# A change to a kernel

A Trainium2 kernel in raw Bass. Each change is traced through the code before it is run; then its result is given, and at the end why.

## The inputs

From the reference program:

~~~python
D_MODEL = 1024
BATCH = 1
SEQ = 256
DEPTH = 1
EPS = 1e-6
D_FF = 2816
MLA_HEADS = 8
MLA_Q_RANK = 384
MLA_KV_RANK = 256
MLA_NOPE = 64
MLA_ROPE = 32
MLA_V = 64
MLA_THETA = 10000.0
MLA_WIDTH = MLA_HEADS * MLA_V
DIL_HEADS = 8
DIL_HEAD_DIM = 64
DIL_PATTERNS = ((128, 1), (512, 4), (2048, 16))
DIL_WIDTH = DIL_HEADS * DIL_HEAD_DIM
ROPE_THETA = 500000.0
ROPE_DIM = DIL_HEAD_DIM // 4
N_BRANCH = 2
Q_BLOCK = 128
NEG = -1e30
IN_SPLITS = (MLA_Q_RANK, MLA_KV_RANK, MLA_ROPE, DIL_WIDTH, DIL_WIDTH, DIL_WIDTH, N_BRANCH * D_MODEL)
IN_DIM = int(sum(IN_SPLITS))
GRID_W = 64
CTX_LEN = 256
CONV_W = 3
M_HEADS = 4
M_HEAD_DIM = 128
M_WIDTH = M_HEADS * M_HEAD_DIM
M_CHUNK = 64
A_HEADS = 4
A_SUB_DIM = 64
A_V_DIM = 2 * A_SUB_DIM
A_WIDTH = A_HEADS * A_V_DIM
ROPE_BASE = 10000.0
ROPE_FREQS = A_SUB_DIM // 4
S_HEADS = 8
S_HEAD_DIM = 64
S_WIDTH = S_HEADS * S_HEAD_DIM
S_GROUPS = 2
S_STATE = 128
S_CHUNK = 64
S_CONV_DIM = S_WIDTH + 2 * S_GROUPS * S_STATE
N_BRANCH_2 = 3
def setup_inputs(seed=0):
    out = dict(first_inputs(seed))
    for name, value in second_inputs(seed + 1).items():
        if name != "x":
            out[name + "_2"] = value
    return out
def setup_inputs(seed=0):
    import zlib
    import numpy as np
    out = dict(_drawn_inputs(seed))
    spreads = {}
    factors = {'ffn2_post_g': 3.69,
     'b_mod_2': 3.35,
     'norm1_g_2': 6.407,
     'norm2_g_2': 5.452,
     'm_conv_w_2': 3.408,
     'm_conv_b_2': 200.0,
     'm_igate_b_2': 200.0,
     'm_fgate_b_2': 2.906,
     'm_norm_g_2': 21.651,
     'a_qnorm_g_2': 8.0,
     'a_knorm_g_2': 8.0,
     'a_lambda_2': 8.0,
     'a_subln_g_2': 22.159,
     's_conv_b_2': 25.104,
     's_d_2': 200.0,
     's_norm_g_2': 8.0}
    for name, (base, spread) in spreads.items():
        noise = np.random.default_rng([zlib.crc32(name.encode()), seed]).standard_normal(out[name].shape)
        drawn = base * np.exp(spread * noise) if base else spread * noise
        out[name] = __import__('jax').numpy.asarray(drawn.astype(out[name].dtype))
    for name, factor in factors.items():
        out[name] = (out[name] * factor).astype(out[name].dtype)
    return out
~~~

## The kernel

This version passes the check below. Parts that the changes do not touch are left out, as marked.

~~~python
from contextlib import ExitStack
import numpy as np
import concourse.bass as bass
from concourse import mybir
F32 = mybir.dt.float32
F32R = mybir.dt.float32r
I32 = mybir.dt.int32
ALU = mybir.AluOpType
ACT = mybir.ActivationFunctionType
AX_X = mybir.AxisListType.X
P = 128
T = 256
TT = 2 * T
D = 1024
DC = D // P
FF = 2816
FC = FF // P
TILE = 1024
# ... lines 19 to 31 left out
def weight_order():
# ... lines 33 to 51 left out
    order.extend(("mk", "cols", n) for n in range(4))
    order.extend(("mq", "cols", n) for n in range(4))
    order.extend(("mv", "wide", n) for n in range(4))
    order.extend(("mo", "cols", n) for n in range(4))
# ... lines 56 to 61 left out
    order.extend(("aq", "cols", n) for n in range(4))
    order.extend(("ak", "cols", n) for n in range(4))
    order.extend(("av", "wide", n) for n in range(4))
# ... lines 65 to 71 left out
NT = len(ORDER)
AT = {(m, n): t for t, (m, _, n) in enumerate(ORDER)}
def columns(names):
    at, n = {}, 0
    for name, width in names:
        at[name] = n
        n += width
    return at, n
VEC, NVEC = columns([
    ("ffn1_pre", 8), ("ffn1_post", 8), ("mix_pre", 8), ("mix_post", 8), ("ffn2_pre", 8), ("ffn2_post", 8),
    ("bgate", 16), ("q_norm", 3), ("kv_norm", 2), ("norm1", 8), ("norm2", 8), ("bmod", 48),
    ("mconv", 24), ("mconv_b", 8), ("mnorm", 4), ("aqn", 1), ("akn", 1), ("subln", 1),
    ("sconv", 24), ("sconv_b", 8), ("sskip", 4), ("snorm", 4), ("fconv", 3 * 2 * FC),
    ("row_bias", 1), ("row_ibias", 1), ("row_alog", 1), ("cond", 16)])
CST, NCST = columns([
    ("ident", P), ("rot_dil", P), ("rot_att", P), ("cos_att", T), ("sin_att", T),
    ("freq", 2), ("dil_bias", 2 * T), ("sign", 1), ("reset", T), ("sel_k", 32), ("sel_kt", P), ("half", 2)])
ROW_F = (0, 32)
ROW_I = (16, 48)
ROW_DT = (64, 96)
def table_constants():
    c = np.zeros((P, NCST), np.float32)
    put = lambda name, a: c.__setitem__((slice(0, a.shape[0]), slice(CST[name], CST[name] + a.shape[1])), a)
    put("ident", np.eye(P, dtype=np.float32))
    r = np.zeros((P, P), np.float32)
    for base in (0, 64):
        for m in range(8):
            r[base + m + 8, base + m] = -1.0
            r[base + m, base + m + 8] = 1.0
    put("rot_dil", r)
    r = np.zeros((P, P), np.float32)
    for base in range(0, P, 32):
        for m in range(16):
            r[base + m + 16, base + m] = -1.0
            r[base + m, base + m + 16] = 1.0
    put("rot_att", r)
    grid_w, freqs = 64, 16
    inv = (np.float32(10000.0) ** (-np.arange(freqs, dtype=np.float32) / freqs)).astype(np.float32)
    t = np.arange(T)
    place = np.stack([t // grid_w, t % grid_w]).astype(np.float32)
    p = np.arange(P)
    ang = place[(p % 64) // 32][:, :] * inv[p % 16][:, None]
    put("cos_att", np.cos(ang).astype(np.float32))
    put("sin_att", np.sin(ang).astype(np.float32))
    f = np.zeros((P, 2), np.float32)
    inv_m = 1.0 / (10000.0 ** (np.arange(16) / 16.0))
    f[:, 0] = np.tile(inv_m, P // 16)
    inv_d = 1.0 / (500000.0 ** (np.arange(8) / 8.0))
    for base in (0, 64):
        f[base:base + 8, 1] = f[base + 8:base + 16, 1] = inv_d
    put("freq", f)
    i = np.arange(T)[:, None]
    j = np.arange(T)[None, :]
    count = (abs(i - j) <= 64) * 1.0 + ((i - j) % 4 == 0) * (abs(i - j) <= 256) + ((i - j) % 16 == 0)
    bias = np.where(count > 0, np.log(np.maximum(count, 1.0)), NEG).astype(np.float32)
    put("dil_bias", bias.reshape(2, P, T).transpose(1, 0, 2).reshape(P, 2 * T))
    s = np.ones((P, 1), np.float32)
    s[0:64] = -1.0
    put("sign", s)
    m = np.ones((P, T), np.float32)
    m[:96, 0::CHUNK] = 0.0
    m[96:, CHUNK - 1::CHUNK] = 0.0
    put("reset", m)
    k = np.zeros((P, 32), np.float32)
    k[0:64, 0] = k[64:, 1] = 1.0
    put("sel_k", k)
    k = np.zeros((P, P), np.float32)
    for n in range(4):
        k[32 * n, 0:64] = k[32 * n + 1, 64:] = 1.0
    put("sel_kt", k)
    h = np.zeros((P, 2), np.float32)
    h[0:64, 0] = h[64:, 1] = 1.0
    put("half", h)
    return c
def regions(names, start=0):
    at, n = {}, start
    for name, width in names:
        at[name] = (n, width)
        n += width
    return at, n
# ... lines 152 to 168 stand in the diff
    ("colr", 2048)], ARENA_2["xdt"][0])
PARTS, END_PARTS = regions([("ring_hi", RING * TILE), ("ring_lo", RING * TILE), ("u_lo", DC * T), ("u_hi", DC * T),
                            ("hidden_hi", 2 * T), ("hidden_lo", 2 * T), ("shifts", 208)], 0)
PART_STARTS = ({"ring_lo": 16, "u_hi": 112, "u_lo": 16, "hidden_hi": 112, "hidden_lo": 144},
               {"ring_lo": 16, "u_hi": 112, "u_lo": 80, "hidden_hi": 112, "hidden_lo": 144},
               {"ring_lo": 16, "u_hi": 112, "u_lo": 80, "hidden_hi": 112, "hidden_lo": 208})
assert SPLIT_AT + END_PARTS <= ARENA_1["tab"][0]
assert END_1 + DC * T <= END_2
assert 3 * HEADS * NOPE <= 2048 and 3 * HEADS * ROPE_D <= 1024
# ... lines 178 to 184 stand in the diff
assert COND_PLACES[0] + TILE <= ARENA_1["tab"][0]
COND_TURN = (5, 3)
COND_FROM = (5, 5 + DC * 5 + 3)
COND_DONE = tuple(a + DC * b for a, b in zip(COND_FROM, COND_TURN))
def tiles_between(a, b):
    return range(AT[a], AT[b] + 1)
SPLIT_TILES, SPLIT_PLACE = [], {}
for tiles, places in ((tiles_between(("cq", 0), ("dv", 3)), range(6)), (tiles_between(("g1", 0), ("g1", 15)), (5, 4)),
                      (tiles_between(("out1", 0), ("out1", 7)), (5, 4, 0, 1, 2, 3)),
                      (tiles_between(("rows", 0), ("sz", 3)), range(6)),
                      (tiles_between(("g2", 0), ("g2", 7)), (18, 19, 20)),
                      (tiles_between(("g2", 8), ("g2", 15)), (21, 18, 25, 21, 18, 22)),
                      (tiles_between(("aq", 0), ("av", 3)), (23, 22, 18)),
                      (tiles_between(("g2", 16), ("g2", 23)), (24, 25, 18)),
                      (tiles_between(("wm", 0), ("wat", 3)), range(12, 18)),
                      (tiles_between(("out2", 0), ("out2", 7)), (12, 13, 0, 1, 2, 3, 4, 5))):
    for i, t in enumerate(tiles):
        SPLIT_TILES.append(t)
        SPLIT_PLACE[t] = places[i % len(places)]
SPLIT_INDEX = {t: i for i, t in enumerate(SPLIT_TILES)}
SINGLE_PLACES = {18: ARENA_2["sg"][0] + 2048, 19: ARENA_2["xdt"][0] + 2048, 20: ARENA_2["xdt"][0] + 3072,
                 21: ARENA_2["mq"][0], 22: ARENA_2["mv"][0], 23: ARENA_2["mv"][0] + TILE,
                 24: HEADS_M, 25: ARENA_2["ys"][0]}
assert SINGLE_PLACES[18] + TILE <= ARENA_2["t0"][0]
INPUT_PARTS = {"mix_pre": 0, "merged1": DC, "ctx": 2 * DC, "norm1": 3 * DC, "merged2": 4 * DC}
LOWERS_2 = FC - 2
def gpsimd_lowers(j):
    return j >= 8 and j % 3 == 2
NORMS = ["ffn1_pre", "ffn1_post", "mix_pre", "q_norm", "kv_norm", "ctx", "mix_post", "ffn2_pre", "ffn2_post",
         "norm1", "norm2"]
NORM_AT = {name: i for i, name in enumerate(NORMS)}
SQUARES = {"q_norm": 3, "kv_norm": 2, "mix_post": 8, "norm2": 8}
DEFERRED = {"ffn1_post": ("ffn1_pre", D), "q_norm": ("mix_pre", Q_RANK), "kv_norm": ("mix_pre", KV_RANK),
            "ffn2_post": ("ffn2_pre", D)}
SQ_BASE = {name: sum(SQUARES.get(m, 4) for m in NORMS[:i]) for i, name in enumerate(NORMS)}
SCALED = ["ffn1_pre", "mix_pre", "ffn2_pre", "norm2"]
POSTS = ["ffn1_post", "mix_post", "ffn2_post"]
FFNS = ["1", "2", "3"]
BANKED = (["cq0", "cq1", "ckv1"]
          + [f"dq{n}" for n in range(4)] + ["kr", "dk0", "rdq0", "dk1", "rdq1", "rkr", "dk2", "dk3", "rdk0", "rdk1"]
          + [f"uq{n}" for n in range(4)] + ["uqr", "ruq"] + [f"uk{n}" for n in range(4)] + [f"g1_{n}" for n in range(16)]
          + [f"m1_{n}" for n in range(8)]
          + ["rows", "mk0"] + [f"mq{n}" for n in range(4)] + ["ish"]
          + [f"mo{n}" for n in range(4)] + [f"sx{n}" for n in range(4)] + [f"sb{n}" for n in range(2)]
          + [f"sc{n}" for n in range(2)] + [f"sz{n}" for n in range(4)] + [f"g2_{n}" for n in range(16)]
          + [f"aq{n}" for n in range(4)] + ["ak0", "raq0", "ak1", "raq1", "ak2", "rak0", "ak3", "rak1",
                                            "krow", "rq", "kb0", "kb1", "kb2", "kb3"]
          + [f"g2_{n}" for n in range(16, 24)])
BANK_AT = {name: i for i, name in enumerate(BANKED)}
KEY_BANKS = {"mk1": 0, "mk2": 1, "mk3": 2}
SMALL = ["kr", "rdq0", "rdq1", "rdk0", "rdk1", "uk0", "uk1", "uk2"] + [f"uq{n}" for n in range(4)] + [
    "uqr", "ruq", "rkr"] + [f"m1_{n}" for n in (0, 2, 4, 6)] + [
    "ish", "krow", "rq", "kb0", "kb1", "kb2", "kb3", "raq0", "raq1", "rak0", "rak1"]
SMALL.sort(key=lambda n: BANK_AT[n])
SMALL_AT = {name: i for i, name in enumerate(SMALL)}
CONV = ([("mk", n, 4 + n) for n in range(4)] + [("mq", n, n) for n in range(4)]
        + [("sx", n, n) for n in range(4)] + [("sb", n, 4 + n) for n in range(2)]
        + [("sc", n, 6 + n) for n in range(2)])
def tile_of(name):
    for m in ("g1_", "g2_"):
        if name.startswith(m):
            return AT[(m[:2], int(name[3:]))]
    if name == "uk3":
        return AT[("uk", 0)]
    if name.startswith("m1_"):
        return AT[("wb", int(name[3:]) // 2)]
    if name == "rows":
        return AT[("rows", 0)]
    return AT[(name.rstrip("0123456789"), int(name[len(name.rstrip("0123456789")):]))]
def two_blocks(nc, dram):
    with ExitStack() as ctx:
        start = -(-nc.sbuf_base // 32) * 32
        low = ctx.enter_context(nc.sbuf_tensor("low", [P, SPLIT_AT], F32))
        high = ctx.enter_context(nc.sbuf_tensor("high", [P, END_ALL - SPLIT_AT], F32))
        parts = nc.alloc_sbuf_tensor_at("parts", [P, END_PARTS], F32R, offset=start + 4 * SPLIT_AT)
        psum = ctx.enter_context(nc.psum_tensor("psum", [P, 8, 512], F32))
        sems = {}
        def S(name):
            if name not in sems:
                sems[name] = ctx.enter_context(nc.semaphore(name))
            return sems[name]
        def place(at, width):
            if at < SPLIT_AT:
                return low[:, at:at + width]
            return high[:, at - SPLIT_AT:at - SPLIT_AT + width]
        def view(table, name, n=None, m=None):
            at, width = table[name]
            v = place(at, width)
            if m is not None:
                return v.rearrange("p (a b c) -> p a b c", a=n, b=m)
            return v if n is None else v.rearrange("p (a b) -> p a b", a=n)
        ring = view(MEM, "ring", RING)
        cond_places = [place(at, TILE) for at in COND_PLACES]
        cond_sums = [place(COND_SUMS + (g + 1) % 3 * TILE, TILE) for g in range(3)]
        cond_sums_ctx = [place(COND_SUMS_CTX + g * TILE, TILE) for g in range(2)]
        h = view(MEM, "h", DC)
        u1 = place(MEM["u"][0], DC * T).rearrange("p (a b) -> p a b", a=DC)
        u2 = view(MEM, "u", DC)
        vec = view(MEM, "vec")
        cst = view(MEM, "cst")
        gates = view(MEM, "gates", 24)
        ctx_raw = place(ARENA_1["wuq"][0], DC * T).rearrange("p (a b) -> p a b", a=DC)
        hidden = view(MEM, "hidden", 2)
        silu = view(MEM, "silu", 2)
# ... lines 289 to 305 stand in the diff
        p2_lo_ctx = u_parts[:, :].rearrange("p (c t) -> p c t", c=DC)
        def ffn_parts(name, n, width):
            return [parts[:, PARTS[name][0] + starts.get(name, 0):PARTS[name][0] + starts.get(name, 0) + n * width]
                    .rearrange("p (a b) -> p a b", a=n) for starts in PART_STARTS]
        ring_hi = parts[:, 0:RING * TILE].rearrange("p (a b) -> p a b", a=RING)
        ring_lo = ffn_parts("ring_lo", RING, TILE)
        u_hi, u_lo = ffn_parts("u_hi", DC, T), ffn_parts("u_lo", DC, T)
        hidden_hi, hidden_lo = ffn_parts("hidden_hi", 2, T), ffn_parts("hidden_lo", 2, T)
        inv_mix = view(MEM, "root")
        inv = view(MEM, "inv")
        roots = place(NORM_COLUMNS, 22)
        inverses = place(NORM_COLUMNS + 22, 22)
        eps_rows = place(NORM_COLUMNS + 44, 22)
        half_gain = place(NORM_COLUMNS + 66, 48)
        ones = view(MEM, "ones")
        small = view(MEM, "small")
        modc = view(MEM, "modc", 48)
        sq = place(MEM["scratch"][0], 2048).rearrange("p (a b) -> p a b", a=DC)
        tmp = place(MEM["scratch"][0] + 2048, 2048).rearrange("p (a b) -> p a b", a=DC)
        cond = small[:, 0:16].rearrange("p (c b) -> p c b", b=2)
        bhalf = small[:, 16:32]
        negmax = small[:, 32:48]
        den = small[:, 48:64]
        rden = small[:, 64:80]
        gmod = small[:, 80:104]
        row_bias = small[:, 104:105]
        row_coef = small[:, 105:106]
        lam = small[:, 106:112]
        g_half = small[:, 112:116]
        g_sub = small[:, 116:117]
        rq = small[:, 120:136]
        dmax = small[:, 136:144]
        bh2 = small[:, 160:184]
        mhalf = small[:, 144:152]
        lam_p = small[:, 184:440]
        eps = small[:, 440:441]
        row_exp = small[:, 441:442]
        ident = cst[:, CST["ident"]:CST["ident"] + P]
        def c(name, width, a=0, b=P):
            return cst[a:b, CST[name]:CST[name] + width]
        def v(name, i=0, a=0, b=P):
            return vec[a:b, VEC[name] + i:VEC[name] + i + 1]
        def half_bank(b, n):
            return psum[:, b, n * T:(n + 1) * T]
        acc = [half_bank(n // 2, n % 2) for n in range(DC)]
        out_acc = acc[:7] + [half_bank(5, 0)]
        PJ = (4, 5)
        SUMS, MOD = 6, 7
        A1 = lambda name, *n: view(ARENA_1, name, *n)
        A2 = lambda name, *n: view(ARENA_2, name, *n)
        cq, ckv, kr = A1("cq", 3), A1("ckv", 2), A1("kr")
        wuq, wkr = A1("wuq", 3), A1("wkr", 8)
        w_nope = place(ARENA_1["p"][0], 3 * HEADS * NOPE).rearrange("p (k b) -> p k b", k=3)
        w_rope = place(ARENA_1["va"][0], 3 * HEADS * ROPE_D).rearrange("p (k b) -> p k b", k=3)
        q, kh, qd, kd = A1("q", 8), A1("kh", 8), A1("qd", 4), A1("kd", 4)
        va, vd = A1("va", 2), A1("vd", 2)
        prob, probt = A1("p", 2, 2), A1("pt", 2, 2)
        oa, ob, tab, sbias, rt = A1("oa", 4), A1("ob", 4), A1("tab", 4), A1("sb", 2, 2), A1("rt")
        merged1 = A1("merged1", 8)
        q_rope = merged1[:, 6:8, :]
        merged2 = tmp
        sq_late = place(END_1, DC * T).rearrange("p (a b) -> p a b", a=DC)
        mq, mk, mv, mo = A2("mq", 4), A2("mk", 4), A2("mv", 4, 4), A2("mo", 4)
        m_heads = place(HEADS_M, 1024).rearrange("p (k h v) -> p k h v", k=2, h=4)
        m_floor = place(MEM["inv"][0], P).rearrange("p (k r) -> p k r", k=2)
        mst, ym = A2("mst", 6), A2("ym", 4)
        sx, sB, sC, sz, ys = A2("sx", 4), A2("sB", 2), A2("sC", 2), A2("sz", 4), A2("ys", 4)
        x_tokens = place(ARENA_2["xdt"][0], 2048).rearrange("p (s f) -> p s f", s=4)
        both_ways = [place(at, 1024).rearrange("p (s t) -> p s t", s=4)
                     for at in (ARENA_2["xdt"][0] + 2048, ARENA_2["xdt"][0] + 3072,
                                ARENA_2["mk"][0], ARENA_2["mk"][0] + 1024)]
        sg = place(ARENA_2["sg"][0], 2048).rearrange("p (g s t) -> p g s t", g=2, s=4)
        t0, tc = A2("t0", 4), A2("tc").rearrange("p (j s r) -> p j s r", j=4, s=4)
        rowm, rowl = A2("rowm", 2), A2("rowl")
        conv_dst = {"mk": mk, "mq": mq, "sx": sx, "sb": sB, "sc": sC}
        aq, ak, av, ya = (view(ATT, n, 4) for n in ("aq", "ak", "av", "ya"))
        raw, z, sp, da, bsum, mrow, r0 = (view(ROWS, n) for n in ("raw", "z", "sp", "da", "b", "m", "r0"))
        colr = view(ROWS, "colr", 4)
        sc0 = MEM["scratch"][0]
        four_d = lambda at: place(at, 2048).rearrange("p (x s t) -> p x s t", x=2, s=4)
        arg = {"m": four_d(MEM["gates"][0] + 8 * T), "s": four_d(ARENA_2["mst"][0])}
        wgt = four_d(MEM["gates"][0] + 16 * T)
        prob2 = low[:, sc0:sc0 + 2048].rearrange("p (x b k) -> p x b k", x=2, b=2)
        probt2 = place(ARENA_2["t0"][0], 1024).rearrange("p (x s t) -> p x s t", x=2, s=4)
        sqa = place(ARENA_2["sx"][0], 2048).rearrange("p (a b) -> p a b", a=4)
        sq_heads = place(ARENA_2["t0"][0] + 1024, 1024).rearrange("p (a b) -> p a b", a=4)
        sqq = place(ARENA_2["t0"][0], 1024).rearrange("p (a b) -> p a b", a=4)
        sq_space = place(ARENA_2["t0"][0] + 1024, 1024).rearrange("p (a b) -> p a b", a=4)
        krow_r = place(ARENA_2["xdt"][0] + 2048, 512)
        krow_i = place(ARENA_2["xdt"][0] + 2560, 512)
# ... lines 396 to 398 left out
        cg, ca = (place(ARENA_2["sz"][0] + n * TT, TT).rearrange("p (a b) -> p a b", a=2)
# ... lines 400 to 420 left out
        def weight_place(t):
# ... lines 422 to 424 left out
            return upper_places[:, at, :] if at < 12 else branch_uppers[:, (at - 12) * TILE:(at - 11) * TILE]
# ... lines 426 to 436 left out
        def _(sp_):
# ... lines 438 to 456 left out
        def _(pe):
# ... lines 458 to 523 left out
            def stay_awake(count, parts_, out=half_bank(MOD, 1)):
                for _ in range(count):
# ... lines 526 to 626 left out
            def split_project(name, out=None, hi=lambda k: p1_hi[:, k, :], lo=lambda k: p1_lo[:, k, :], **kw):
# ... lines 628 to 632 left out
            for k in range(DC):
# ... lines 634 to 636 left out
                for n in range(3):
                    mm = split_product(latent_banks[f"cq{n}"], queries[n], slice(k * P, (k + 1) * P),
                                       (p1_hi[:, k, :], p1_lo[:, k, :]), k == 0, k == DC - 1)
                    if k == DC - 1:
                        mm.then_inc(S("tiles_used"), 1)
            split_cols(tile_of("ckv0"), latent_banks["ckv0"], lambda k: p1_hi[:, k, :], lambda k: p1_lo[:, k, :])
# ... lines 643 to 680 left out
            for kk in range(4):
                w_hi, w_lo = split_weights(AT[("dv", kk)])
                for n in range(2):
                    for j in range(2):
                        k, cols_ = 2 * kk + j, slice(j * 512, (j + 1) * 512)
                        toks = slice(n * P, (n + 1) * P)
                        pe.matmul(psum[:, n, :], p1_hi[:, k, toks], w_hi[:, cols_], start=k == 0, stop=False)
                        pe.matmul(psum[:, n, :], p1_hi[:, k, toks], w_lo[:, cols_], start=False, stop=False)
                        mm = pe.matmul(psum[:, n, :], p1_lo[:, k, toks], w_hi[:, cols_], start=False, stop=k == DC - 1)
# ... lines 690 to 794 left out
            for n in range(8):
                split_cols(AT[("out1", n)], out_acc[n], lambda k: p1_hi[:, k, :], lambda k: p1_lo[:, k, :],
# ... lines 797 to 852 left out
            for n in range(4):
                split_project(f"mq{n}", None, *lat_parts)
# ... lines 855 to 859 left out
            split_wide("mv", 4, lambda k, n: p2_hi[:, k, n // 2, n % 2 * P:(n % 2 + 1) * P],
                       lambda k, n: p2_lo[:, k, n // 2, n % 2 * P:(n % 2 + 1) * P], (0, 1, 2, 3))
            for n in range(4):
                split_project(f"mo{n}", None, *lat_parts)
# ... lines 864 to 896 left out
            def m_scores(hd):
# ... lines 898 to 903 left out
                for s in range(4):
                    mm = pe.matmul(psum[:, 2 + s // 2, s % 2 * T:(s % 2 + 1) * T], mk[:, hd, s * P:(s + 1) * P],
                                   mq[:, hd, :], start=True, stop=True)
# ... lines 907 to 915 left out
            def m_sums(i):
# ... lines 917 to 922 left out
                for k in range(2):
                    tiles = [s for s in range(4) if (d, k, s) not in ((0, 0, 3), (1, 1, 0))]
                    for s in tiles:
                        mm = pe.matmul(psum[:, 6 + d, k * T:k * T + P + 1], wgt[:, d, s, k * P:(k + 1) * P],
                                       mv[:, (s + 2 * d) % 4, hd, :], start=s == tiles[0], stop=s == tiles[-1])
# ... lines 928 to 1022 left out
            for n in range(1, 4):
                split_project(f"aq{n}", None, *lat_parts)
# ... lines 1025 to 1030 left out
            turn_pair("raq0", aq[:, 0:2, :])
            split_project("ak1", bank("ak1"), *both_parts)
            evacuated(pe, "aq2", "aq3")
            turn_pair("raq1", aq[:, 2:4, :])
            split_project("ak2", bank("ak2"), *both_parts)
            evacuated(pe, "ak0", "ak1")
            turn_pair("rak0", ak[:, 0:2, T:TT])
# ... lines 1038 to 1041 left out
            for kk in range(4):
                split_wide_tile("av", kk, 4, lambda k, n: p2_hi[:, k, n // 2, n % 2 * P:(n % 2 + 1) * P],
                                lambda k, n: p2_lo[:, k, n // 2, n % 2 * P:(n % 2 + 1) * P], (6, 7, 2, 3))
                if kk == 0:
                    evacuated(pe, "ak2", "ak3")
                    turn_pair("rak1", ak[:, 2:4, T:TT])
# ... lines 1048 to 1052 left out
            def a_scores(i):
# ... lines 1054 to 1061 left out
                for b in range(2):
                    mm = pe.matmul(psum[:, (0 if i % 2 == 0 else 6) + b, :], aq[64 * b:64 * b + 64, hd, j * P:(j + 1) * P],
                                   ak[64 * b:64 * b + 64, hd, :], start=True, stop=True)
# ... lines 1065 to 1072 left out
            def a_values(i):
# ... lines 1074 to 1076 left out
                for s in range(4):
                    mm = pe.matmul(psum[:, 3, 0:P], av[:, s, i // 2 * P:(i // 2 + 1) * P], probt2[:, i % 2, s, :],
# ... lines 1079 to 1143 left out
            def out_chunks(n, first, last, start):
                w = split_weights(AT[("out2", n)])
                for k in range(first, last):
                    pe.wait_ge(S("input_parts"), INPUT_PARTS["merged2"] + k + 1)
                    mm = split_product(out_acc[n], w, slice(k * P, (k + 1) * P), (p1_hi[:, k, :], p1_lo[:, k, :]),
# ... lines 1149 to 1159 left out
            stay_awake(12, p1_hi)
# ... lines 1161 to 1164 left out
            stay_awake(6, p1_hi)
            spread("norm2")
            stay_awake(14, p1_hi)
            ffn(2)
        @block.scalar
        def _(act):
# ... lines 1171 to 1268 left out
            def merged_upper(merged, name, tiles={}):
                for n in range(DC):
                    act.wait_ge(S("merged"), (8 if name == "merged2" else 0) + n + 1)
                    act.activation(p1_hi[:, n, :], merged[:, n, :], ACT.Copy).then_inc(S("input_uppers"), 1)
# ... lines 1273 to 1322 left out
            for n in range(DC):
                act.wait_ge(S("residual"), n + 1)
                act.activation(p1_hi[:, n, :], h[:, n, :], ACT.Identity, scale=v("mix_pre", n)).then_inc(S("input_uppers"), 1)
# ... lines 1326 to 1412 left out
            for k in range(16):
                evacuated(act, f"g1_{k}")
                act.activation(gates[:, k, :], rt[:, k % 2 * T:(k % 2 + 1) * T], ACT.Tanh, scale=0.5,
# ... lines 1416 to 1483 left out
            def conv_center(i):
                m, n, wt = CONV[i]
                name = f"{m}{n}"
                wide_ = m in ("mk", "sx") or m == "sb"
                product_ready(act, name)
                table = "mconv" if m in ("mk", "mq") else "sconv"
# ... lines 1490 to 1492 left out
            def conv_silu(i):
                m, n, wt = CONV[i]
                table = "mconv" if m in ("mk", "mq") else "sconv"
# ... lines 1496 to 1513 left out
            act.wait_ge(S("tiles_used"), AT[("mv", 3)] + 1)
            for n in range(4):
                act.activation(mv[:, n, :, 0:P], psum[:, n, :].rearrange("p (h v) -> p h v", h=4), ACT.Copy)\
                   .then_inc(S("mv_copied"), 1)
            for n in range(4):
                weight_upper(AT[("rows", 0)] + 17 + n)
                copy_bank(f"mo{n}", mo[:, n, :], None, ACT.Tanh, scale=0.5)
# ... lines 1521 to 1534 left out
            def m_scores(hd):
# ... lines 1536 to 1538 left out
                act.activation(mst[:, 0:4, :], psum[:, 2:4, :], ACT.Copy, scale=SCALE_M).then_inc(S("m_scores_part"), 1)
                act.activation(mst[:, 4:6, :], psum[:, 2, :], ACT.Copy, scale=SCALE_M).then_inc(S("m_scores_copied"), 1)
# ... lines 1541 to 1554 left out
            for i in range(8):
                if i < 7:
                    m_exps(i + 1)
                copy_bank(f"g2_{i}", gates[:, i, :], None, ACT.Tanh, scale=0.5)
# ... lines 1559 to 1579 left out
            for hd in range(8):
                if hd < 7:
                    s_exps(hd + 1)
                copy_bank(f"g2_{8 + hd}", gates[:, 8 + hd, :], None, ACT.Tanh, scale=0.5)
                weight_upper(AT[("g2", 11 + hd)] if hd < 5 else AT[("aq", hd - 5)])
# ... lines 1585 to 1593 left out
            def queries(n):
                product_ready(act, f"aq{n}")
                act.activation(sqq[:, n, :], bank(f"aq{n}")[:, 0:T], ACT.Square).then_inc(S("q_squares"), 1)
                copy_bank(f"aq{n}", aq[:, n, :], None, ACT.Identity, scale=v("aqn"))
            queries(0)
            weight_upper(AT[("aq", 3)])
# ... lines 1600 to 1602 left out
            weight_upper(AT[("ak", 0)])
            queries(2)
            weight_upper(AT[("ak", 1)])
# ... lines 1606 to 1608 left out
            weight_upper(AT[("ak", 2)])
            for n in range(4):
                product_ready(act, f"ak{n}")
                act.activation(sqa[:, n, :], bank(f"ak{n}"), ACT.Square).then_inc(S("k_squares"), 1)
                copy_bank(f"ak{n}", ak[:, n, :], bank(f"ak{n}"), ACT.Identity, scale=v("akn"))
                weight_upper(AT[("ak", 3)] + n)
                if n == 0:
                    act.wait_ge(S("branches"), 1)
                    act.activation(bp[:, 0, 0], ym, ACT.Copy).then_inc(S("branch_uppers"), 1)
                if n == 1:
                    act.wait_ge(S("branches"), 5)
                    act.activation(bp[:, 2, 0], ys, ACT.Copy).then_inc(S("branch_uppers"), 1)
            copy_bank("krow", krow_r, bank("krow"), ACT.Sqrt, scale=1.0 / 64, bias=eps)
            copy_bank("rq", rq, bank("rq")[:, 0:16], ACT.Sqrt, scale=1.0 / 64, bias=eps)
            weight_upper(AT[("av", 3)])
# ... lines 1624 to 1627 left out
            act.wait_ge(S("tiles_used"), AT[("av", 3)] + 1)
            for n, b in enumerate((6, 7, 2, 3)):
                act.activation(av[:, n, :], psum[:, b, :], ACT.Copy).then_inc(S("av_copied"), 1)
            weight_upper(AT[("g2", 18)])
            copy_bank("g2_16", gates[:, 16, :], None, ACT.Tanh, scale=0.5)
# ... lines 1633 to 1642 left out
            def head_squares(hd):
                act.wait_ge(S("a_out"), 2 * hd + 2)
                act.activation(sq_heads[:, hd, :], ya[:, hd, :], ACT.Square).then_inc(S("branch_squares"), 1)
            a_exps(0)
            for i in range(8):
                if i < 7:
                    copy_bank(f"g2_{17 + i}", gates[:, 17 + i, :], None, ACT.Tanh, scale=0.5)
# ... lines 1650 to 1668 left out
            def head_upper(hd):
                act.wait_ge(S("branches"), 6 + hd)
                act.activation(bp[:, 1, 0, hd], ya[:, hd, :], ACT.Copy).then_inc(S("branch_uppers"), 1)
# ... lines 1672 to 1678 left out
            def merged_uppers(count, first, last):
                act.wait_ge(S("merged2"), count)
                act.activation(p1_hi[:, first:last, :], merged2[:, first:last, :], ACT.Copy)\
# ... lines 1682 to 1721 left out
        def _(dve):
# ... lines 1723 to 1888 left out
            def input_lower_1(n):
                dve.wait_ge(S("input_uppers"), n + 1)
                dve.scalar_tensor_tensor(out=p1_lo[:, n, :], in0=h[:, n, :], scalar=v("mix_pre", n), in1=p1_hi[:, n, :],
# ... lines 1892 to 2015 left out
            for n in range(8):
                name = f"m1_{n}"
                product_ready(dve, name)
                link(dve.scalar_tensor_tensor(out=rt[:, 0:T], in0=gates[:, n, :], scalar=1.0, in1=bank(name)[:, 0:T],
                                              op0=ALU.add, op1=ALU.mult))
                dve.scalar_tensor_tensor(out=rt[:, T:TT], in0=gates[:, 8 + n, :], scalar=1.0, in1=bank(name)[:, T:TT],
# ... lines 2022 to 2025 left out
                if n:
                    input_lower(INPUT_PARTS["merged1"] + n - 1, p1_lo[:, n - 1, :], merged1[:, n - 1, :], p1_hi[:, n - 1, :])
            input_lower(INPUT_PARTS["merged1"] + 7, p1_lo[:, 7, :], merged1[:, 7, :], p1_hi[:, 7, :])
# ... lines 2029 to 2090 left out
            def conv(i):
                m, n, wt = CONV[i]
                name = f"{m}{n}"
                wide_ = m in ("mk", "sx", "sb")
                table = "mconv" if m in ("mk", "mq") else "sconv"
# ... lines 2096 to 2168 left out
            def m_weights(i):
# ... lines 2170 to 2172 left out
                dve.tensor_tensor(wgt[:, d], wgt[:, d], mst[:, 2 * d:2 * d + 4, :], ALU.mult).then_inc(S("m_weights"), 1)
# ... lines 2174 to 2197 left out
            def open_gate(hd):
                evacuated(dve, f"mo{hd}")
                link(dve.tensor_scalar(mo[:, hd, :], mo[:, hd, :], 1.0, g_half[:, hd:hd + 1], ALU.add, ALU.mult))
# ... lines 2201 to 2251 left out
            dve.tensor_tensor(ym.rearrange("p (b h) t -> p b (h t)", b=2), psum[:, 2:4, :],
                              mo.rearrange("p (b h) t -> p b (h t)", b=2), ALU.mult).then_inc(S("branches"), 1)
# ... lines 2254 to 2259 left out
            for n, (x, name) in enumerate([(aq[:, 0:2, :], "raq0"), (aq[:, 2:4, :], "raq1"),
                                           (ak[:, 0:2, T:TT], "rak0"), (ak[:, 2:4, T:TT], "rak1")]):
# ... lines 2262 to 2264 left out
                if n < 2:
                    b, whole = ((0, ym), (2, ys))[n]
                    dve.wait_ge(S("branch_uppers"), n + 1)
# ... lines 2268 to 2274 left out
            for n in range(4):
                product_ready(dve, f"kb{n}")
                dve.tensor_tensor(ak[:, n, :], ak[:, n, :], bank(f"kb{n}"), ALU.mult).then_inc(read_done(f"kb{n}"), 1)
# ... lines 2278 to 2294 left out
            def a_out(i):
                dve.wait_ge(S("a_values"), i + 1)
                dve.tensor_copy(ya[:, i // 2, i % 2 * P:(i % 2 + 1) * P], psum[:, 3, 0:P]).then_inc(S("a_out"), 1)
# ... lines 2298 to 2316 left out
            def head_norm(hd):
                dve.wait_ge(S("head_spread"), max(hd + 1, 2))
                dve.scalar_tensor_tensor(out=ya[:, hd, :], in0=ya[:, hd, :], scalar=g_sub, in1=head_spread(hd),
                                         op0=ALU.mult, op1=ALU.mult).then_inc(S("branches"), 1)
            def head_lower(hd):
                dve.wait_ge(S("branch_uppers"), 3 + hd)
                dve.tensor_tensor(bp[:, 1, 1, hd], ya[:, hd, :], bp[:, 1, 0, hd], ALU.subtract)\
# ... lines 2324 to 2336 left out
            def gated(dst, m, pair):
# ... lines 2338 to 2340 left out
                return dve.scalar_tensor_tensor(out=dst, in0=gates[:, 8 * s + 2 * pair:8 * s + 2 * pair + 2, :], scalar=1.0,
                                                in1=both_chunks(bank_), op0=ALU.add, op1=ALU.mult)
            def merged_lower(first, last, count):
                dve.wait_ge(S("input_uppers"), count)
                dve.tensor_tensor(p1_lo[:, first:last, :], merged2[:, first:last, :], p1_hi[:, first:last, :], ALU.subtract)\
                   .then_inc(S("input_parts"), last - first)
            for pair in range(4):
# ... lines 2348 to 2359 left out
                else:
                    dve.wait_ge(S("tiles_used"), AT[("wat", 3)] + 1)
                    for a in range(2):
                        ins = dve.scalar_tensor_tensor(out=third[:, a, :], in0=gates[:, 14 + a, :], scalar=1.0,
# ... lines 2364 to 2396 left out
        def _(pool):
# ... lines 2398 to 2465 left out
            pool.memset(mv[:, :, :, P:P + 1], 1.0).then_inc(S("v_ones"), 1)
# ... lines 2467 to 2487 left out
            weights_lower(AT[("aq", 0)], AT[("aq", 0)])
            pool.wait_ge(S("s_weights"), 8)
            weights_lower(AT[("aq", 1)], AT[("g2", 18)])
# ... lines 2491 to 2493 left out
def two_pi_parts():
    parts, rest = [], TWO_PI
    for _ in range(3):
# ... lines 2497 to 2502 left out
def _stream(x):
# ... lines 2504 to 2512 left out
    mats = {
# ... lines 2514 to 2519 left out
        "rows": rows, "mq": w2[:, 0:512], "mk": w2[:, 512:1024], "mv": w2[:, o2[1]:o2[2]],
        "mo": w2[:, o2[2]:o2[3]], "aq": w2[:, o2[4]:o2[5]], "ak": w2[:, o2[5]:o2[6]], "av": w2[:, o2[6]:o2[7]],
# ... lines 2522 to 2524 left out
    out = np.empty((NT, P, TILE), np.float32)
    for t, (m, kind, n) in enumerate(ORDER):
# ... lines 2527 to 2537 left out
        out[t] = a.reshape(P, TILE)
# ... lines 2539 to 2563 left out
def kernel(**inputs):
# ... lines 2565 to 2570 left out
    arrays = {
        "conditioning": np.ascontiguousarray(
            np.asarray(x["w_mod_2"])[0].reshape(DC, P, 2, 3, TILE).transpose(2, 0, 3, 1, 4)).reshape(6 * DC, P, TILE),
# ... lines 2574 to 2588 left out
~~~

## The check

Each version is built for the chip and then run in the instruction-level simulator with its race detector on. The run must end, and the outputs must be finite and agree with the reference within bounds. A version can fail by a data race, a semaphore race, a deadlock, NaN or inf, wrong values, a read of memory that it has not written, or a refusal by the build. The simulator fills memory that was never written with NaN and refuses most reads of bytes that still belong to an earlier tile.

## Change 1, to the kernel above

~~~diff
--- before.py
+++ after.py
@@ -152,17 +152,17 @@
 MEM, END_COMMON = regions([
     ("ring", RING * TILE), ("h", DC * T), ("u", DC * TT), ("vec", NVEC), ("cst", NCST),
     ("hidden", 2 * T), ("silu", 2 * T), ("root", T), ("inv", T), ("ones", P), ("small", 448), ("modc", 96),
-    ("scratch", 4096), ("gates", 24 * T)])
+    ("before_scratch", 48), ("scratch", 4096), ("after_scratch", 16), ("gates", 24 * T)])
 SPLIT_AT = MEM["gates"][0]
 ARENA_1, END_1 = regions([
     ("cq", 768), ("ckv", 512), ("q", 2048), ("kh", 2048), ("qd", 1024), ("kd", 1024), ("va", 1024),
     ("vd", 1024), ("p", 1024), ("pt", 1024), ("oa", 1024), ("ob", 1024), ("merged1", 2048),
     ("tab", 1024), ("sb", 1024), ("rt", 512), ("kr", 256), ("wuq", 2304), ("wkr", 256)], END_COMMON)
 ARENA_2, END_2 = regions([
-    ("mq", 1024), ("mk", 2048), ("mv", 2064), ("mo", 1024), ("mst", 1536), ("ym", 1024),
+    ("mq", 1024), ("mk", 2048), ("mv", 2064), ("after_mv", 48), ("mo", 1024), ("mst", 1536), ("ym", 1024),
     ("sx", 2048), ("sB", 1024), ("sC", 512), ("sz", 1024), ("ys", 1024), ("xdt", 4096), ("sg", 3072),
     ("t0", 512), ("tc", 1024), ("rowm", 512), ("rowl", 256)], END_COMMON)
-ATT, _ = regions([("aq", 1024), ("ak", 2048), ("av", 2048), ("after_av", 16), ("mo", 1024), ("ya", 1024)],
+ATT, _ = regions([("aq", 1024), ("ak", 2048), ("av", 2048), ("after_av", 64), ("mo", 1024), ("ya", 1024)],
                  ARENA_2["mq"][0])
 ROWS, END_ROWS = regions([
     ("raw", 512), ("z", 512), ("sp", 512), ("da", 512), ("b", 512), ("m", 512), ("r0", 512),
@@ -178,7 +178,8 @@
 HEADS_M = END_2
 COND_SUMS = SPLIT_AT + END_PARTS
 COND_PLACES = (COND_SUMS + 3 * TILE, END_1, END_1 + TILE)
-COND_SUMS_CTX = END_1 + 2 * TILE
+LATE_PARTS = END_1 + 48
+COND_SUMS_CTX = LATE_PARTS + 2 * TILE
 NORM_COLUMNS = COND_SUMS_CTX + 2 * TILE
 END_ALL = NORM_COLUMNS + 128
 assert HEADS_M + 1024 <= NORM_COLUMNS
@@ -289,17 +290,17 @@
         own_parts = nc.alloc_sbuf_tensor_at("own_parts", [P, RING * TILE], F32R, offset=start + 4 * MEM["ring"][0])
         u_parts = nc.alloc_sbuf_tensor_at("u_parts", [P, DC * TT], F32R, offset=start + 4 * MEM["u"][0])
         scratch_parts = nc.alloc_sbuf_tensor_at("scratch_parts", [P, DC * TT], F32R, offset=start + 4 * MEM["scratch"][0])
-        late_parts = nc.alloc_sbuf_tensor_at("late_parts", [P, DC * T], F32R, offset=start + 4 * END_1)
+        late_parts = nc.alloc_sbuf_tensor_at("late_parts", [P, DC * T], F32R, offset=start + 4 * LATE_PARTS)
         tile_lo = own_parts[:, :].rearrange("p (a b) -> p a b", a=RING)
         upper_places = parts[:, 0:12 * TILE].rearrange("p (a b) -> p a b", a=12)
-        branch_uppers = nc.alloc_sbuf_tensor_at("branch_uppers", [P, 6 * TILE], F32R, offset=start + 4 * (ARENA_2["xdt"][0] - 6 * TILE))
+        branch_uppers = nc.alloc_sbuf_tensor_at("branch_uppers", [P, 6 * TILE], F32R, offset=start + 4 * (ARENA_2["xdt"][0] - 64 - 6 * TILE))
         single_uppers = {n: nc.alloc_sbuf_tensor_at(f"single_upper_{n}", [P, TILE], F32R, offset=start + 4 * at)[:, :]
                          for n, at in SINGLE_PLACES.items()}
         branch_parts = nc.alloc_sbuf_tensor_at("branch_parts", [P, 6 * 4 * T], F32R,
-                                               offset=start + 4 * ARENA_2["xdt"][0])
+                                               offset=start + 4 * (ARENA_2["xdt"][0] - 16))
         bp = branch_parts[:, :].rearrange("p (b x c t) -> p b x c t", b=3, x=2, c=4)
-        p1_hi = u_parts[:, DC * T:2 * DC * T].rearrange("p (a b) -> p a b", a=DC)
-        p1_lo = late_parts[:, :].rearrange("p (a b) -> p a b", a=DC)
+        p1_hi = late_parts[:, :].rearrange("p (a b) -> p a b", a=DC)
+        p1_lo = u_parts[:, DC * T:2 * DC * T].rearrange("p (a b) -> p a b", a=DC)
         p2_hi = scratch_parts[:, :].rearrange("p (s c t) -> p c s t", s=2, c=DC)
         p2_lo = u_parts[:, :].rearrange("p (c s t) -> p c s t", c=DC, s=2)
         p2_hi_ctx = scratch_parts[:, 0:DC * T].rearrange("p (c t) -> p c t", c=DC)
~~~

### Trace

1. The diff, hunk by hunk.
   - MEM gains "before_scratch" (48 columns) and "after_scratch" (16), so scratch moves by 48 and gates, `SPLIT_AT` and both arenas by 64.
   - ARENA_2 gains "after_mv" (48), moving everything from mo on. ATT's "after_av" grows from 16 to 64.
   - `LATE_PARTS = END_1 + 48` is a new name, and `COND_SUMS_CTX` is now counted from it.
   - `late_parts` moves to `LATE_PARTS`. `branch_uppers` starts at xdt - 64 - 6*TILE instead of xdt - 6*TILE. `branch_parts` starts at xdt - 16 instead of xdt.
   - `p1_hi` and `p1_lo` exchange memory: `p1_hi` goes to `late_parts`, `p1_lo` to the second half of `u_parts`.
   - No semaphore, wait or PSUM bank is altered.

2. MEM padding. Both new names are pure gaps. `scratch_parts`, `sq`, `tmp`, `prob2` all take `MEM["scratch"][0]`, and gates users take `MEM["gates"][0]`, so each moves with its region. The shifts are 48 columns for scratch and 64 for gates, 192 and 256 bytes, each a multiple of 4 and of 32, so fp32 element alignment holds. This closes.

3. ARENA_2, counted in columns from `END_COMMON`: mq 0, mk 1024, mv 3072 to 5136, gap to 5184, mo 5184, mst 6208, ym 7744, sx 8768, sB 10816, sC 11840, sz 12352, ys 13376 to 14400, xdt 14400, sg 18496, t0 21568, tc 22080, rowm 23104, rowl 23616, `END_2` 23872. ATT: aq 0, ak 1024, av 3072 to 5120, gap 64, mo 5184, ya 6208. Does mo still have one address under both tables? Yes, 5184 in each, so `open_gate`'s buffer is undisturbed.

4. `late_parts`. ARENA_1 adds up to 20992, so `END_1` is 20992 and `LATE_PARTS` is 21040, ending at 23088. The old placement was 20992 to 23040 with t0 at 21520. Relative to t0 it started 528 columns below, and 21568 - 528 = 21040, so the overlap with single place 18 (20544 to 21568), t0 and tc is kept. The end 23088 is under `END_2` 23872. `COND_SUMS_CTX` at `LATE_PARTS` + 2048 = 23088 starts where `late_parts` ends. `sq_late` stays at `END_1`, 48 columns lower. It covers mostly the same memory, and its uses are left out.

5. The exchange of `p1_hi` and `p1_lo`. Their types and shapes agree: both F32R, `[P, 8, 256]`. The matmul lambdas and the subtractions name the views, so hi and lo keep their meaning. A question arises about old occupants: `COND_PLACES` holds `END_1` and `END_1 + TILE`, under the new `p1_hi`, and the first writer there is now ScalarE after `act.wait_ge(S("residual"), n + 1)` instead of VectorE in `input_lower_1`. The readers of the conditioning tiles are in left-out lines, so this stays undecided from the printed text. The second half of `u_parts` also lies under `p2_lo`, and for merged2 the new writer VectorE waits in `merged_lower` itself only on `input_uppers`. The earlier `p2_lo` readers on TensorE feed the gate products that precede merged2 in time, so no failure is shown there.

6. `branch_uppers`. xdt - 64 - 6144 is 8192, ending 14336. The six places are 8192, 9216, 10240, 11264, 12288 and 13312. In the old geometry, moved by 48, place 17 sat exactly on ys and place 16 exactly on sz. Now place 17 covers the last 64 columns of sz and the first 960 of ys, and place 12 begins at ym + 448 instead of ym + 512. These are filled for wm to wat. ym and ys are read whole into `bp` before the branch products, and the exact waits on the fill are left out. No fault follows from the printed lines here.

7. `branch_parts`. It starts at 14400 - 16 = 14384 and runs for 6144 columns to 20528. ys ends at 14400. So `bp` columns 0 to 15 are ys columns 1008 to 1023, that is `ys[:, 3, 240:256]`. The view `"p (b x c t) -> p b x c t"` with b=3, x=2, c=4 puts `bp[:, 0, 0]` at columns 0 to 1023, so its first 16 columns, the upper part of ym head 0, tokens 0 to 15, land on ys. Is ys dead when they are written?

8. ScalarE's loop over ak, run by hand. At n = 0 it does `act.wait_ge(S("branches"), 1)` and `act.activation(bp[:, 0, 0], ym, ACT.Copy)`, writing 14384 to 15408. At n = 1 it does `act.wait_ge(S("branches"), 5)` and `act.activation(bp[:, 2, 0], ys, ACT.Copy)`, reading 13376 to 14400. At n = 2 and 3 it touches neither. So ys is read whole after its last 16 columns were the target of the write at n = 0. ys is live.

9. Who orders the two? `branches` reaches 1 with VectorE's whole-ym `tensor_tensor(...).then_inc(S("branches"), 1)`. ScalarE asks for 5 before it takes ys and for `6 + hd` before ya heads, so counts 2 to 5 stand for ys being finished after ym. ScalarE's write waits only for 1. The ys lines themselves are left out, but the thresholds place the ys completions after the value 1. Engines run independently, as the Trainium skill's architecture page states, and unsynchronised access to one memory is a hazard. Nothing printed holds ScalarE's write until 5, or holds the finishing of ys until that write has ended.

10. Both interleavings, followed. If ys is finished after the ScalarE write, the first 16 columns of `bp[:, 0, 0]` are replaced by ys values. If ScalarE writes later, ys loses its last 16 columns and the copy at n = 1 carries ym values into `bp[:, 2, 0]`. VectorE's lower for `(2, ys)` also reads those bytes, after `branch_uppers` reaches 2. Neither order gives a correct pair: the same 64 bytes per partition must hold two values at once. Could the old layout have had this? There `bp` began at xdt, exactly where ys ended, so no.

11. The other end of `bp`: 20528 is below place 18 at 20544, and `both_ways`, `krow_r` and `krow_i` overlap `bp` as before, shifted by 16 columns. `krow_r` at xdt + 2048 = 16448 to 16960 lies within `bp[:, 1, 0]` (16432 to 17456), which is written later by `head_upper`, and just above the end of `bp[:, 0, 1]` at 16432. This closes.

12. Weighing. The overlap of `bp[:, 0, 0]` with `ys[:, 3, 240:256]` is certain from the arithmetic. Damaged values follow in every order, but the unordered ScalarE write against VectorE's work on ys between `branches` 1 and 5 comes first in time, and the race detector sees it regardless of timing. The conditioning question of step 5 would, if real, be of the same class. The forecast is a data race, with wrong values as the alternative if the ys writes happen to be ordered by unseen lines.

Verdict before the run: it fails with a data race (chance of passing: 5 in 100).

### Result

The version failed with a data race.

~~~text
RaceCondition: Single-core race (core 0)
WRITE(branch_parts_63) without proper synchronization with prior op WRITE(high) which is DVE instruction #810, but this WRITE is only synchronized with DVE instructions through #805.
Prior Instruction I-9578 : DVE TensorScalarPtr out=[dt.float32@high_set+20288:[[31408, 128], [1, 256]]] in=[dt.float32@high_set+20288:[[31408, 128], [1, 256]], dt.float32@low_set+12499:[[20848, 128], [1, 1]], dt.float32@low_set+14736:[[20848, 128], [1, 256]]] op0=AluOpType.mult reverse0=False op1=AluOpType.mult reverse1=False apply_transpose=False is_tensor_scalar_addr=False is_scalar_tensor_tensor=True is_tensor_tensor_scan=False negate_second_output=False  update:S[branches]++1
Current Instruction I-7700 : ACT Activation wait:S[branches]>=1 out=[dt.float32r@branch_parts_63_set:[[6144, 128], [1, 1024]]] in=[dt.float32@high_set+13888:[[31408, 128], [1, 1024]], 0, 1, 0] func=ActivationFunctionType.Copy  update:S[branch_uppers]++1
  Fi
~~~

## Trying a fix

Steps 7 to 9 found it: prior I-9578 writes `ys[:, 3, :]` at high+20288; current I-7700, waiting for branches>=1, writes branch_parts over its tail. The repair needs separation. A 64-column gap after ys supplies it, keeps both new offsets, and returns place 17 from sz's tail to ys.

~~~diff
--- before.py
+++ after.py
@@ -161,5 +161,5 @@
 ARENA_2, END_2 = regions([
     ("mq", 1024), ("mk", 2048), ("mv", 2064), ("after_mv", 48), ("mo", 1024), ("mst", 1536), ("ym", 1024),
-    ("sx", 2048), ("sB", 1024), ("sC", 512), ("sz", 1024), ("ys", 1024), ("xdt", 4096), ("sg", 3072),
+    ("sx", 2048), ("sB", 1024), ("sC", 512), ("sz", 1024), ("ys", 1024), ("after_ys", 64), ("xdt", 4096), ("sg", 3072),
     ("t0", 512), ("tc", 1024), ("rowm", 512), ("rowl", 256)], END_COMMON)
 ATT, _ = regions([("aq", 1024), ("ak", 2048), ("av", 2048), ("after_av", 64), ("mo", 1024), ("ya", 1024)],
~~~

From END_COMMON, ys ends at 14400 and xdt starts at 14464, so branch_parts runs from 14448 to 20592, below place 18 at 20608. branch_uppers ends at 14400. HEADS_M ends at 24960, under NORM_COLUMNS at 25136, so END_ALL does not grow. The remaining risk is the exchange of p1_hi and p1_lo: sq_late still overlaps late_parts, and a later conflict may have been hidden. The printed arithmetic favours a pass. Chance of passing: 84 in 100.

The patched version passed the check.

The run confirms that the patch clears the reported race and that no second fault appears in the simulator; the patched version was not run on a chip. It cures the fault by placement and adds no wait. Both offsets from `xdt` stay, but `branch_parts` and the weight places sit 64 columns higher than the change put them. `late_parts` now starts 592 columns below `t0` instead of 528. No single hunk was proven alone.

## Why change 1 failed

The deciding rule, from the message, is that a write to bytes another engine writes must be ordered with that write. ScalarE's wait for `branches` at 1 does not cover the increment that the `ys` write itself makes. In the kernel before the change disjoint placement protected the pair, because `bp` began where `ys` ended. A chip would be harmed: the Trainium skill's architecture page calls unsynchronised access a real hazard (not run).

The trace in hindsight. The forecast was right. Steps 7 to 9 decided it, with the 16-column overlap and the waits for 1 and 5.

Step 10 is false in one detail: "the first 16 columns of `bp[:, 0, 0]` are replaced by ys values". The named DVE instruction reads and writes the same 256 columns, so a ScalarE write before its read leaves `ym` values multiplied by that instruction's other two operands, not ys values. Its conclusion stands.

Step 9 rested on left-out `ys` lines; the message supplies one of them. Steps 4, 5 and 6 left `sq_late`, the conditioning places and the branch weight waits unseen. The patched version keeps the first two at their columns and puts weight place 17 back exactly on `ys`. The simulator met no fault in that layout, which does not test the change's own position of the weight places.

To carry over. When an aliased buffer's start moves a few columns below a region boundary, compute which slice of the neighbouring region it now covers, and check that the accesses through both names are ordered and that each value there is read for the last time before the other name's write replaces it.
